# A change to a kernel

A Trainium2 kernel in raw Bass. Each change is traced through the code before it is run; then its result is given, and at the end why.

## The inputs

From the reference program:

~~~python
D_MODEL = 1024
BATCH = 1
SEQ = 512
DEPTH = 2
DEC_BATCH = 1
DEC_SEQ = 256
PAST_LEN = 128
N_MEM = 256
EPS = 1e-6
S5_WIDTH = D_MODEL // 2
S5_GROUP = 16
S5_GROUPS = S5_WIDTH // S5_GROUP
S5_STATE = 64
GLA_HEADS = 4
GLA_DV = (D_MODEL // 2) // GLA_HEADS
GLA_DK = GLA_DV // 2
GLA_RANK = 16
GLA_TAU = 16.0
GLA_CHUNK = 64
GLA_QK = GLA_HEADS * GLA_DK
GLA_V = GLA_HEADS * GLA_DV
EV_COLS = S5_WIDTH + 2 * GLA_QK + 2 * GLA_V + 2 * GLA_RANK
EV_SPLITS = (S5_WIDTH, S5_WIDTH + GLA_QK, S5_WIDTH + 2 * GLA_QK,
             S5_WIDTH + 2 * GLA_QK + GLA_V, S5_WIDTH + 2 * GLA_QK + 2 * GLA_V)
DIFF_HEADS = 8
DIFF_DK = 64
DIFF_DV = 2 * DIFF_DK
Q_BLOCK = 128
X_HEADS = 4
X_DH = D_MODEL // X_HEADS
D_FF = 4 * D_MODEL
N_EVEN = (DEPTH + 1) // 2
N_ODD = DEPTH // 2
kernel_name = "hybrid_s5_gla_diffattn_encoder"
~~~

The reference program's inputs, by name, type and shape:

~~~text
x_prompt: float32 [1, 512, 1024]
x_sample: float32 [1, 256, 1024]
mem_prompt: float32 [1, 256, 1024]
mem_sample: float32 [1, 256, 1024]
norm_mix: float32 [2, 1024]
norm_cross: float32 [2, 1024]
norm_mem: float32 [2, 1024]
norm_mlp: float32 [2, 1024]
ev_w_in: float32 [1, 1024, 2080]
ev_w_out: float32 [1, 1024, 1024]
s5_lambda_re: float32 [1, 2, 32, 64]
s5_lambda_im: float32 [1, 2, 32, 64]
s5_log_step: float32 [1, 2, 32]
s5_b_re: float32 [1, 2, 32, 64, 16]
s5_b_im: float32 [1, 2, 32, 64, 16]
s5_c_re: float32 [1, 2, 32, 16, 64]
s5_c_im: float32 [1, 2, 32, 16, 64]
s5_d: float32 [1, 32, 16]
s5_w_glu: float32 [1, 512, 512]
gla_w_gate: float32 [1, 2, 16, 256]
gla_b_gate: float32 [1, 2, 256]
gla_norm: float32 [1, 128]
od_w_in: float32 [1, 1024, 3072]
od_w_out: float32 [1, 1024, 1024]
diff_q_norm: float32 [1, 64]
diff_k_norm: float32 [1, 64]
diff_lambda_q1: float32 [1, 64]
diff_lambda_k1: float32 [1, 64]
diff_lambda_q2: float32 [1, 64]
diff_lambda_k2: float32 [1, 64]
diff_norm: float32 [1, 128]
x_w_q: float32 [2, 1024, 1024]
x_w_kv: float32 [2, 1024, 2048]
x_w_o: float32 [2, 1024, 1024]
x_q_norm: float32 [2, 256]
x_k_norm: float32 [2, 256]
mlp_w1: float32 [2, 1024, 4096]
mlp_w2: float32 [2, 4096, 1024]
~~~

## The kernel

This version passes the check below. Parts that the changes do not touch are left out, as marked.

~~~python
import math
from collections import deque
from contextlib import ExitStack
from itertools import zip_longest
import numpy as np
import concourse.bass as bass
from concourse import mybir
F32 = mybir.dt.float32
F32R = mybir.dt.float32r
U8 = mybir.dt.uint8
ALU = mybir.AluOpType
ACT = mybir.ActivationFunctionType
AX = mybir.AxisListType
P = 128
D = 1024
KT = D // P
TP, TS = 512, 256
# ... lines 18 to 60 left out
WT = {}
for _n in WT_ORDER:
    WT[_n] = sum({"din": 24, "kv0": 16, "kv1": 16, "ev": 17}.get(_p, 8) for _p in WT_ORDER[:WT_ORDER.index(_n)])
class Signal:
    def __init__(self, ctx, nc, name):
        self.sem = ctx.enter_context(nc.semaphore(name))
# ... lines 67 to 69 left out
    def take(self, n):
        self.base += n
        return self.base - n
class Chain:
    def __init__(self, sig):
        self.sig = sig
# ... lines 76 to 86 left out
    def __call__(self, ins):
        ins.then_inc(self.sig.sem, 1)
        if self.reg is None:
            self.n += 1
            self.eng.wait_ge(self.sig.sem, self.sig.base + self.n)
        else:
            self.in_loop += 1
            self.eng.wait_ge(self.sig.sem, self.reg * self.per + (self.sig.base + self.n + self.in_loop))
# ... lines 95 to 97 left out
def build(nc, params, x_in, mem_in, wt_in, wglu_in, wgate_in, bc_in, tab_in, u_dram, y_dram, k_dram, v_dram, qk_dram, vog_dram,
          lr_dram, out):
    ctx = ExitStack()
    with ctx:
        def sb(name, shape, dt=F32, on=ctx):
            return on.enter_context(nc.sbuf_tensor(name, shape, dt))
        def sig(name):
            return Signal(ctx, nc, name)
# ... lines 106 to 108 left out
        ps = ctx.enter_context(nc.psum_tensor("ps", [P, 8, 512], F32))
# ... lines 110 to 115 left out
        dchain = sig("dchain")
        achain = sig("achain")
        dve_chain, act_chain = Chain(dchain), Chain(achain)
# ... lines 119 to 121 left out
        over = ExitStack()
# ... lines 123 to 126 left out
        over = ExitStack()
# ... lines 128 to 130 left out
        in_hP = sb("in_hP", [P, KT, TP], F32R)
        in_lP = sb("in_lP", [P, KT, TP], F32R)
        def mixer_in():
# ... lines 134 to 137 left out
            in_h, in_l = mix_h, mix_l
# ... lines 139 to 194 left out
            wh, wr, td, tf = sig("m_wh"), sig("m_wr"), sig("m_td"), sig("m_tf")
            p_in, p_out = sig("m_pin"), sig("m_pout")
            zeros = sig("m_zeros")
            sqd, acd, ssum, sroot, an, ah, ar = (sig(f"m_{n}") for n in ("sqd", "acd", "ssum", "sroot", "an", "ah", "ar"))
            dec_ready = sig("m_dec")
            ud, t_v, vt_done, vt_ready, cl_ready, lag_done, rt_copied, rt_ready, m_loaded = (sig(f"m_{n}") for n in (
                "ud", "tv", "vtd", "vtr", "cl", "lag", "rtc", "rtr", "ml"))
            bu_done, st_ready, y_done, yg_ready = (sig(f"m_{n}") for n in ("bu", "st", "yd", "ygr"))
            vtile, vcopied = sig("m_vt"), sig("m_vc")
            ul = [sig(f"m_ul{i}") for i in range(2)]
            meml, msq, msum, mroot, man, mah, mar = (sig(f"m_mem{n}") for n in ("l", "sq", "sum", "root", "an", "ah", "ar"))
            parked = [sig(f"m_park{i}") for i in range(3)]
            v_parked = [sig(f"m_vpark{i}") for i in range(2)]
# ... lines 208 to 221 left out
            def cmul(dr, di, ar_, ai, br, bi, t, conj=False, done=None):
# ... lines 223 to 226 left out
                nc.vector.tensor_tensor(dr, t[0], t[1], ALU.add if conj else ALU.subtract)
                if conj:
                    last = nc.vector.tensor_tensor(di, t[3], t[2], ALU.subtract)
                else:
                    last = nc.vector.tensor_tensor(di, t[3], t[2], ALU.add)
# ... lines 232 to 235 left out
            def load_weight(eng, n):
                eng.dma_start(wraw[:, n % NRAW, :, :], wt_in[WT["ev"] + n].rearrange("p (k n) -> p k n", k=KT)).then_inc(wl[n % NRAW].sem, 16)
            def load_next(eng, n):
                if n + NRAW < NT:
                    load_weight(eng, n + NRAW)
                else:
                    m = n + NRAW - NT
                    eng.dma_start(wraw[:, n % NRAW, :, :], wt_in[WT["kv0"] + KV_ORDER[m]].rearrange("p (k n) -> p k n", k=KT))\
# ... lines 244 to 279 left out
            def pe_tile(pe, n, b=None):
# ... lines 281 to 287 left out
                for z, (lo, hi) in enumerate(((0, TP), (TP, T))):
                    if n >= 1:
                        pe.wait_ge(tf.sem, 2 * n - 1 + z)
                    if n == NAT and z == 0:
                        for j, (w_, x_) in enumerate(((whi[:, n % NHI], in_h), (whi[:, n % NHI], in_l), (wlo[:, n % NRAW], in_h))):
# ... lines 293 to 299 left out
                        last.then_inc(td.sem, 1)
                        continue
                    for k in range(KT):
# ... lines 303 to 308 left out
                        for j, (w_, x_) in enumerate(((whi[:, n % NHI], in_h), (whi[:, n % NHI], in_l), (wlo[:, n % NRAW], in_h))):
                            last = nc.tensor.matmul(ps[0:m, z, 0:hi - lo], w_[:, k, 0:m], x_[:, k, lo:hi],
                                                    start=(k == 0 and j == 0), stop=(k == KT - 1 and j == 2))
                    last.then_inc(td.sem, 1)
# ... lines 313 to 377 left out
            def high(a, n):
# ... lines 379 to 381 left out
                if n >= NAT + NHI:
                    a.wait_ge(td.sem, 2 * (n - NHI + 1))
                nc.scalar.activation(whi[:, n % NHI, :, :], wraw[:, n % NRAW, :, :], ACT.Copy).then_inc(wh.sem, 1)
            def act_tile(a, n, b=None):
                high(a, n + NHI - 1)
                for z, (lo, hi) in enumerate(((0, TP), (TP, T))):
                    a.wait_ge(td.sem, 2 * n + 1 + z)
# ... lines 389 to 432 left out
            def act_mem(a, k):
                a.wait_ge(man.sem, k + 1)
                nc.scalar.activation(in_hP[:, k, :], mbuf[k % len(mbuf)], ACT.Copy).then_inc(mah.sem, 1)
# ... lines 436 to 469 left out
            def dve_cl(v, b, parts=(0, 1)):
# ... lines 471 to 477 left out
                for i in parts:
                    nc.vector.tensor_tensor(cl[:, i], cb[0], qb[i], ALU.mult)
                    dve_chain(nc.vector.tensor_tensor(tmp, cb[1], qb[1 - i], ALU.mult))
                    last = nc.vector.tensor_tensor(cl[:, i], cl[:, i], tmp, ALU.subtract if i else ALU.add)
# ... lines 482 to 485 left out
            def dve_rot(v, b):
# ... lines 487 to 496 left out
                dve_chain(nc.vector.tensor_tensor(o[1], o[1], four[1], ALU.add))
            def dve_rt(v, b):
                v.wait_ge(rt_copied.sem, b + 1)
                for q in range(4):
                    last = nc.vector.tensor_tensor(rt[:, 2 * q:2 * q + 2, SC - 1, :], dd[:, GB * b + 2 * q:GB * b + 2 * q + 2, :], lag0[q], ALU.add)
                last.then_inc(rt_ready.sem, 1)
            def dve_input(v, b):
# ... lines 504 to 512 left out
                nc.vector.tensor_tensor(g3(z_[0]), t_[0], t_[1], ALU.add)
                dve_chain(nc.vector.tensor_tensor(g3(z_[1]), t_[3], t_[2], ALU.subtract))
            def dve_scan(v, b):
                er, ei = rot[0][:, :, :], rot[1][:, :, :]
                v.wait_ge(dec_ready.sem, b + 1)
                for i in range(2):
                    ins = nc.vector.tensor_tensor_scan(out=z_[i], data0=dec, data1=z_[i], initial=0.0, op0=ALU.mult, op1=ALU.add)
# ... lines 520 to 526 left out
            def dve_states(v, b):
                for i, op in ((0, ALU.subtract), (1, ALU.add)):
# ... lines 529 to 534 left out
            def dve_mem_root(v):
                bank, to = ps[:, 4, :], ymem[:, :]
                v.wait_ge(mroot.sem, 1)
                dve_chain(nc.vector.scalar_tensor_tensor(bank, bank, float(D * EPS), to, ALU.add, ALU.mult))
                dve_chain(nc.vector.scalar_tensor_tensor(bank, bank, -0.5 / D, to, ALU.mult, ALU.mult))
                dve_chain(nc.vector.scalar_tensor_tensor(to, bank, 1.5, to, ALU.add, ALU.mult))
# ... lines 541 to 547 left out
            def dve_mem_residue(v, k):
                v.wait_ge(mah.sem, k + 1)
                nc.vector.tensor_tensor(in_lP[:, k, :], mbuf[k % len(mbuf)], in_hP[:, k, :].bitcast(F32), ALU.subtract).then_inc(mar.sem, 1)
            TILES = [(6, 7), (8, 9, 10), (11, 12, 13), (14, 15, 16)]
            with nc.Block() as block:
# ... lines 553 to 606 left out
                def _(pe):
                    pe.wait_ge(zeros.sem, 1)
                    pe_zeros()
                    for i in range(4):
                        pe.wait_ge(acd.sem, i + 1)
                        nc.tensor.matmul(ps[:, 2, :], ones, pair[i][:, 0:512], start=(i == 0), stop=(i == 3))
                        last = nc.tensor.matmul(ps[:, 3, 0:TS], ones, pair[i][:, 512:T], start=(i == 0), stop=(i == 3))
# ... lines 614 to 643 left out
                    for k in range(KT):
                        pe.wait_ge(mar.sem, k + 1)
                        for j, (w_, x_) in enumerate(((whi[:, 3], in_hP), (whi[:, 3], in_lP), (wlo[:, NT % NRAW], in_hP))):
# ... lines 647 to 650 left out
                def _(a):
# ... lines 652 to 677 left out
                    high(a, 1)
                    for k in range(KT):
                        a.wait_ge(an.sem, k + 1)
                        nc.scalar.activation(in_h[:, k, :], x[:, k, :], ACT.Copy).then_inc(ah.sem, 1)
# ... lines 682 to 723 left out
                def _(v):
# ... lines 725 to 730 left out
                    ts(S["kk"], S["zi"], 1.0 / (2 * math.pi), MAGIC, ALU.mult, ALU.add)
                    ts(S["kk"], S["kk"], -MAGIC, None, ALU.add)
                    dve_chain(nc.vector.scalar_tensor_tensor(S["r"], S["kk"], -TWO_PI_HI, S["zi"], ALU.mult, ALU.add))
                    dve_chain(nc.vector.scalar_tensor_tensor(S["r"], S["kk"], -TWO_PI_LO, S["r"], ALU.mult, ALU.add))
# ... lines 735 to 738 left out
                    ts(S["cos"], S["t0"], -2.0, 1.0, ALU.mult, ALU.add)
                    tt(S["lbr"], S["mag"], S["cos"], ALU.mult)
                    tt(S["lbi"], S["mag"], S["sin"], ALU.mult)
                    ts(S["nr"], S["lbr"], -1.0, None, ALU.add)
                    tt(S["t0"], pcol("lre"), pcol("lre"), ALU.mult)
                    tt(S["t1"], pcol("lim"), pcol("lim"), ALU.mult)
                    tt(S["den"], S["t0"], S["t1"], ALU.add)
# ... lines 746 to 749 left out
                    for i in range(4):
                        v.wait_ge(sqd.sem, 2 * i + 2)
                        nc.vector.tensor_tensor(pair[i], square[2 * i % 4], square[2 * i % 4 + 1], ALU.add).then_inc(acd.sem, 1)
# ... lines 753 to 766 left out
                    dve_chain(nc.vector.scalar_tensor_tensor(bank, bank, float(D * EPS), y0, ALU.add, ALU.mult))
                    dve_chain(nc.vector.scalar_tensor_tensor(bank, bank, -0.5 / D, y0, ALU.mult, ALU.mult))
                    dve_chain(nc.vector.scalar_tensor_tensor(y0, bank, 1.5, y0, ALU.add, ALU.mult))
# ... lines 770 to 772 left out
                    for k in range(KT):
                        v.wait_ge(ah.sem, k + 1)
                        nc.vector.tensor_tensor(in_l[:, k, :], x[:, k, :], in_h[:, k, :].bitcast(F32), ALU.subtract).then_inc(ar.sem, 1)
# ... lines 776 to 852 left out
                    dve_mem_residue(v, 6)
                    dve_mem_residue(v, 7)
                    low_tail(v, 1)
                    dve_chain.close()
            fs.close()
            return mem[:, :, :], ymem[:, :], mem_reload
        def trunk_tail(mem, ymem, mem_reload):
            NHI = 4
            LO = {"P": 0, "S": TP}
            N = {"P": TP, "S": TS}
# ... lines 863 to 881 stand in the diff
            over.close()
            ring = {g: sb(f"ring{g}", [P, 2, N[g]], on=fl) for g in "PS"}
            acc = {g: sb(f"acc{g}", [P, N[g]], on=fl) for g in "PS"}
            ones64_r = sb("ones64_r", [P, P], F32R, on=fl)
            y = {g: sb(f"y{g}", [P, N[g]], on=fl) for g in "PS"}
            rq = {g: sb(f"rq{g}", [P, XH * BL[g]], on=fl) for g in "PS"}
            at = sb("at", [P, 2, 512], on=fl)
            half = ring["P"][:, 1, :]
            nones = sb("nones", [P, P], on=fl)[:, :]
            dist = sb("dist", [P, DIST], on=fl)
            st = sb("st", [P, 2, 8], on=fl)
            lam = sb("lam", [P, 8], on=fl)
            def part(g, lo, k, n):
                return R[g][:, lo:lo + k * n].rearrange("p (k n) -> p k n", k=k)
            qx = {g: part(g, 0, KT, N[g]) for g in "PS"}
            km = {g: part(g, KT * N[g], KT, 256) for g in "PS"}
            vm = {g: part(g, KT * N[g] + 2048, 2, D) for g in "PS"}
            dq = {g: part(g, 0, KT, N[g]) for g in "PS"}
            dk = {g: part(g, KT * N[g], KT, N[g]) for g in "PS"}
            dv = {g: part(g, 2 * KT * N[g], BL[g], D) for g in "PS"}
            ktmp = part("P", 10240, 4, TP).rearrange("p (r j) n -> p r j n", r=2)
            vtmp = sb("vtmp", [P, 2, TP], on=fl)
# ... lines 904 to 912 left out
            gset = {"A": R["S"][:, 0:3072], "B": xf[:, 0:3072]}
            state_ = part("S", 3072, 2, 1024).rearrange("p z (c e) -> p z c e", e=DV)
            wglu = part("S", 3072, 4, 512)
            gm = R["S"][:, 5120:5632]
            gluP = [R["P"][:, 8704 + 512 * i:9216 + 512 * i] for i in range(3)] + [R["S"][:, 5632:6144]]
            eglu = [gset["A"][:, 768 * i:768 * i + 768] for i in range(2)]
            gluS = [gset["A"][:, 1536 + 256 * i:1792 + 256 * i] for i in range(2)]
            koT = at
            lr = dist[0:32, 0:T]
            wg = acc["P"][0:32, :].rearrange("p (z n) -> p z n", z=2)
            masks = acc["S"]
            ga = sb("ga", [P, 2, 2, 8], on=fl)
            def fbuf(g, h):
                if g == "S":
                    return ring["S"][:, 0, :], ring["S"][:, 1, :], y["S"][:, :]
                return tuple(gset["A"][:, 512 * i:512 * i + 512] for i in range(3 * (h % 2), 3 * (h % 2) + 3))
            wl = wl_tail
            wh, wr, td = wh_tail, wr_tail, td_tail
            tf = [sig(f"tf{i}") for i in range(2)]
            gs = {g: {n: sig(f"{n}_{g}") for n in ("sqd", "sql", "acd", "ssum", "sroot", "snew", "an", "ah", "ar", "ap", "hx",
                                                   "qad", "tqd", "vtr", "vcp", "kvl", "kad", "ksc")} for g in "PS"}
            gs["F"] = {n: sig(f"{n}_F") for n in ("sqd", "ssum", "sroot", "snew", "an")}
            sc_done, neg, expd, prob, tr, trc, outd, ofree = (sig(f"att_{n}") for n in (
                "sc", "neg", "exp", "prob", "tr", "trc", "out", "ofree"))
            lam_a, disl = sig("lam_a"), sig("disl")
            stored = sig("stored")
            lrl, yl, mkl = sig("lrl"), sig("yl"), sig("mkl")
            qkl, ogl, xl = ({g: sig(f"{n}_{g}") for g in "PS"} for n in ("qkl", "ogl", "xl"))
            glud, glx, gle, gld = sig("glud"), sig("glx"), sig("gle"), sig("gld")
            zd, ein, eout, din, dout, krd, qrd, ktd, ktr, scd, scr, kvd, wrd, ood, oor, fsig = (sig(f"gla_{n}") for n in (
                "zd", "ein", "eout", "din", "dout", "krd", "qrd", "ktd", "ktr", "scd", "scr", "kvd", "wrd", "ood", "oor", "fsig"))
            kout, vout = ([sig(f"{n}{i}") for i in range(2)] for n in ("kout", "vout"))
            def cols(g, lo=0, n=None):
                return slice(LO[g] + lo, LO[g] + lo + (N[g] if n is None else n))
            class Stat:
                def __init__(self, g, mat, n, width, to):
                    self.g, self.mat, self.n, self.width, self.to, self.bank, self.lo = g, mat, n, width, to, 2, 0
                    z = gs[g]
                    self.root, self.new = z["sroot"].take(1) + 1, z["snew"].take(1) + 1
                    self.sum = None if mat is None else z["ssum"].take(1) + 1
                    self.use, self.half, self.free = None, None, None
            class Norm:
                def __init__(self, g, gain, src=None, root=None, stat=True):
                    z = gs[g]
                    self.g, self.gain, self.src = g, gain, x[:, :, cols(g)] if src is None else src
                    self.root = y[g] if root is None else root
                    self.loaded = None
                    if stat:
                        self.sq, self.ac = z["sqd"].take(KT), z["acd"].take(KT - 1)
                        self.stat = Stat(g, ones, N[g], D, self.root)
                        self.stat.half = half if g == "P" else None
                    self.an, self.ah, self.ar = z["an"].take(KT), z["ah"].take(KT), z["ar"].take(KT)
# ... lines 965 to 967 left out
                def ready(self, k):
                    return gs[self.g]["ar"].sem, self.ar + k + 1
            class Up:
                def __init__(self, g):
                    self.hx = gs[g]["hx"].take(KT)
                    self.m = {}
                def ready(self, k):
                    m = self.m[k]
                    return tf[m % 2].sem, m // 2 + 1
            class Cross:
                def __init__(self, g, layer):
                    self.g, self.layer = g, layer
                    self.halves = N[g] // 256
                    self.n = XH * self.halves
                    self.b = sc_done.take(self.n)
                    for s_ in (neg, expd, prob, tr, trc, outd):
                        s_.take(self.n)
                    self.ob = ofree.take(self.n)
                    self.kv = gs[g]["kvl"].take(32) + 32
                def ready(self, k):
                    return ofree.sem, self.ob + (k // 2) * self.halves + self.halves
            class Diff:
                def __init__(self, g):
# ... lines 991 to 993 left out
                    self.b = sc_done.take(self.n)
                    for s_ in (neg, expd, prob, tr, trc, outd):
                        s_.take(self.n)
                    self.ob = ofree.base
                    self.sq = z["sqd"].take(DH)
                    self.an, self.ah, self.ar = z["an"].take(DH), z["ah"].take(DH), z["ar"].take(DH)
                    self.stats = []
                    for h in range(DH):
                        self.stats.append(Stat(g, ones, N[g], 128, y[g]))
                        self.stats[h].use = (z["an"], self.an + h + 1)
                def ready(self, k):
                    return gs[self.g]["ar"].sem, self.ar + k + 1
# ... lines 1006 to 1009 left out
            class Gla:
                def __init__(self, g):
                    z = gs[g]
                    self.g, self.ah, self.ar, self.an = g, z["ah"].take(KT), z["ar"].take(KT), gs["F"]["an"].take(GH)
                    self.sq = gs["F"]["sqd"].take(GH)
                    self.stats = [Stat("F", ones, N[g], DV, fbuf(g, h)[2]) for h in range(GH)]
# ... lines 1016 to 1022 left out
                def ready(self, k):
                    return gs[self.g]["ar"].sem, self.ar + k + 1
# ... lines 1025 to 1030 left out
            class Unit:
                def __init__(self, i, g, t, set_, lo):
                    self.i, self.g, self.t, self.n, self.C = i, g, t, N[g], N[g] // CH
                    b = [gset[set_][:, lo + j * N[g]:lo + (j + 1) * N[g]] for j in range(6)]
                    self.gate, self.qrel, self.krel = (b[0], b[3]), (b[1], b[4]), (b[2], b[5])
            class Memory:
                def __init__(self, layer, ready):
                    z = gs["P"]
                    self.kind, self.g, self.w0, self.ready, self.n, self.layer = "mem", "P", WT[f"kv{layer}"], ready, 2 * KT, layer
                    self.rhs, self.norm, self.up = (in_h["P"], in_l["P"]), None, None
                    self.sq, self.kad, self.ksc = z["sqd"].take(KT), z["kad"].take(XH), z["ksc"].take(XH)
                    self.vtr, self.vcp = z["vtr"].take(KT), z["vcp"].take(KT)
                    self.stats = [Stat("P", ones, TP, 256, y["P"]) for _ in range(XH)]
                    for h in range(XH):
# ... lines 1045 to 1055 stand in the diff
                        half = XH // 2 * BL[g]
                        self.stats = [Stat(g, None, half, 256, rq[g][:, half * j:half * j + half]) for j in range(2)]
                        for j, s_ in enumerate(self.stats):
                            s_.use, s_.lo = (z["snew"], s_.new), half * j
                    if kind == "qkv":
                        self.sq, self.sl = z["sqd"].take(16), z["sql"].take(16)
                        self.ap = z["ap"].take(16)
                        self.stats = [Stat(g, ones64_r[:, :], N[g], 64, y[g]) for _ in range(16)]
                        for i in range(16):
                            self.stats[i].use = (z["ap"], self.ap + i + 1)
                            self.stats[i].bank = 2 if i % 2 == 0 else 6
                        self.vtr, self.vcp = z["vtr"].take(KT), z["vcp"].take(KT)
# ... lines 1068 to 1100 left out
            class Mlp:
                def __init__(self, g, layer, first, last):
                    self.order = []
                    for f in range(FB):
                        up = Up(g)
                        u = Product("up", g, WT[f"up{layer}{f}"], first.ready, up=up)
                        d = Product("res", g, WT[f"dn{layer}{f}"], up.ready, rhs=(hid_h[g], hid_l[g]), norm=last if f == FB - 1 else None)
# ... lines 1108 to 1115 left out
            def attach(first, steps):
                for j, st_ in enumerate(steps):
                    if first + j < len(slots):
                        slots[first + j][1].extend(st_)
                    else:
                        assert first + j == len(slots)
# ... lines 1122 to 1136 left out
            m1 = Memory(1, n1.ready)
# ... lines 1138 to 1161 left out
            run(Product("res", "S", WT["eo"], gl["S"].ready, norm=nS))
            nP = Norm("P", "cross0")
            later([], *norm_steps(nS, PAIRS))
            run(Product("res", "P", WT["eo"], gl["P"].ready, norm=nP))
            q = Product("q", "S", WT["q0"], nS.ready)
            later(*norm_steps(nP, FINE))
            run_q(q)
            qp = Product("q", "P", WT["q0"], nP.ready)
# ... lines 1170 to 1177 left out
            run(Product("res", "S", WT["o0"], a.ready, norm=nS))
            later([], *norm_steps(nS, PAIRS))
            nP = Norm("P", "mlp0")
            run(Product("res", "P", WT["o0"], ap_.ready, norm=nP))
# ... lines 1182 to 1189 left out
            qkv = Product("qkv", "S", WT["din"], nS1.ready, n=24)
# ... lines 1191 to 1200 left out
            run(Product("res", "S", WT["dout"], dS.ready, norm=nS))
            later([], *norm_steps(nS, PAIRS))
            mP.run(6)
            q = Product("q", "S", WT["q1"], nS.ready)
# ... lines 1205 to 1213 left out
            run(Product("res", "S", WT["o1"], a.ready, norm=nS))
            later([], [], [], *norm_steps(nS, ONES))
            qkv = Product("qkv", "P", WT["din"], nP1.ready, n=24)
# ... lines 1217 to 1224 left out
            run(Product("res", "P", WT["dout"], dP.ready, norm=nP))
            later([], *norm_steps(nP, FINE))
            mS.run(10)
            qp = Product("q", "P", WT["q1"], nP.ready)
# ... lines 1229 to 1235 left out
            run(Product("res", "P", WT["o1"], ap_.ready, norm=nP))
# ... lines 1237 to 1244 left out
            for prod, i, m in tiles:
                if prod.kind == "res" and prod.w0 == WT[f"dn1{FB - 1}"]:
# ... lines 1247 to 1257 left out
            def load_weights(sp, n):
                prod, i, m = tiles[n]
                sp.wait_ge(td.sem, n - NRAW + 1)
                sp.dma_start(wraw[:, ws(n), :, :], wt_in[prod.w0 + i].rearrange("p (k n) -> p k n", k=KT)).then_inc(wl[ws(n)].sem, 16)
            def store(sp, m):
# ... lines 1263 to 1280 left out
                sp.dma_start(out.rearrange("(k p) t -> p k t", p=P)[:, i, cols(g)], x[:, i, cols(g)]).then_inc(stored.sem, 16)
# ... lines 1282 to 1287 left out
            def high(a, n):
                a.wait_ge(wl[ws(n)].sem, 16 * (n // NRAW + 1))
                if n >= NHI:
                    a.wait_ge(td.sem, n - NHI + 1)
# ... lines 1292 to 1294 left out
                nc.vector.tensor_tensor(wlo[:, ws(n), :, :], wraw[:, ws(n), :, :],
                                        whi[:, (n + 3) % NHI, :, :].bitcast(F32), ALU.subtract).then_inc(wr.sem, 1)
            pe_last = [None]
            def pe_bank(pe, s):
                if pe_last[0] is not None:
                    pe.wait_ge(*pe_last[0])
                pe_last[0] = s
            def pe_tile(pe, t):
                prod, i, m = t
                pe.wait_ge(wr.sem, m + 1)
                if m >= 2:
# ... lines 1306 to 1311 stand in the diff
                    for j, (w_, x_) in enumerate(((w_h, h_), (w_h, l_), (w_l, h_))):
                        last = nc.tensor.matmul(ps[:, m % 2, 0:N[prod.g]], w_[:, k, :], x_[:, k, :],
                                                start=(k == 0 and j == 0), stop=(k == KT - 1 and j == 2))
                last.then_inc(td.sem, 1)
            def pe_post(pe, t):
                prod, i, m = t
                g, z = prod.g, gs[prod.g]
                if prod.kind == "q" and i % 2 == 1:
                    h = i // 2
                    if h % 2 == 0:
# ... lines 1322 to 1355 left out
            def pe_nstat(pe, nm):
# ... lines 1357 to 1360 left out
                nc.tensor.matmul(ps[:, nm.stat.bank, 0:N[nm.g]], ones if nm.stat.half is None else nones, acc[nm.g][:, :],
# ... lines 1362 to 1407 left out
            def pe_diff_scores(pe, a, qkv_, t):
# ... lines 1409 to 1414 left out
                if t < a.n:
# ... lines 1416 to 1419 left out
                    for zz in range(2):
                        rows = slice(64 * zz, 64 * zz + 64)
                        last = nc.tensor.matmul(ps[:, 3 + zz, 0:N[g]], dq[g][rows, h, b * P:(b + 1) * P], dk[g][rows, h, :],
                                                start=True, stop=True)
                    last.then_inc(sc_done.sem, 1)
            def pe_diff(pe, a, qkv_, t):
# ... lines 1426 to 1447 left out
                if a.last(t - 4):
# ... lines 1449 to 1451 left out
                    nc.tensor.matmul(ps[:, 2, 0:N[g]], ones, ring[g][:, 0, :], start=True, stop=True).then_inc(z["ssum"].sem, 1)
            act_y = {"P": None, "S": None, "F": None}
            def act_stat(a, s, ready=None):
                z = gs[s.g]
                a.wait_ge(*(ready or (z["ssum"].sem, s.sum)))
# ... lines 1457 to 1473 left out
            def act_tile(a, t):
                prod, i, m = t
                g, z, b = prod.g, gs[prod.g], m % 2
                acc_ps = ps[:, b, 0:N[g]]
                if prod.kind == "res":
                    if prod.norm is not None:
                        a.wait_ge(tf[b].sem, m // 2 + 1)
                        act_square(a, prod.norm, i, x[:, i, cols(g)])
                elif prod.kind == "mem":
                    h, j = i % KT // 2, i % 2
                    a.wait_ge(td.sem, m + 1)
# ... lines 1485 to 1500 left out
                elif prod.kind == "q":
                    a.wait_ge(td.sem, m + 1)
# ... lines 1503 to 1506 left out
                elif prod.kind == "qkv":
                    a.wait_ge(td.sem, m + 1)
# ... lines 1509 to 1523 left out
                elif prod.kind == "up":
                    a.wait_ge(td.sem, m + 1)
                    act_chain(nc.scalar.activation(acc_ps, acc_ps, ACT.Relu))
                    act_chain(nc.scalar.activation(acc_ps, acc_ps, ACT.Square))
                    nc.scalar.activation(hid_h[g][:, i, :], acc_ps, ACT.Copy).then_inc(z["hx"].sem, 1)
# ... lines 1529 to 1534 left out
            def act_fin(a, nm, lo, hi):
                z = gs[nm.g]
                if lo == 0 and nm.after is not None:
                    a.wait_ge(td.sem, nm.after.last + 1)
                for k in range(lo, hi):
                    a.wait_ge(z["an"].sem, nm.an + k + 1)
                    nc.scalar.activation(in_h[nm.g][:, k, :], ring[nm.g][:, k % 2, :], ACT.Copy).then_inc(z["ah"].sem, 1)
# ... lines 1542 to 1572 left out
            def act_diff_copy(a, d_, t):
                g, z = d_.g, gs[d_.g]
                if 0 <= t - 2 < d_.n:
# ... lines 1576 to 1579 left out
                    nc.scalar.activation(at[:, q_ % 2, 0:N[g]], ps[:, 5, 0:N[g]], ACT.Copy).then_inc(trc.sem, 1)
                if d_.last(t - 3):
                    h = (t - 3) // BL[g]
                    a.wait_ge(outd.sem, d_.b + t - 2)
                    nc.scalar.activation(ring[g][:, 0, :], ps[:, 6 + h % 2, 0:N[g]], ACT.Square).then_inc(z["sqd"].sem, 1)
                if d_.last(t - 4):
                    act_stat(a, d_.stats[(t - 4) // BL[g]])
                if d_.last(t - 5):
                    h = (t - 5) // BL[g]
                    a.wait_ge(z["an"].sem, d_.an + h + 1)
                    nc.scalar.activation(in_h[g][:, h, :], ring[g][:, 1, :], ACT.Copy).then_inc(z["ah"].sem, 1)
            def dve_stat(v, s):
                z, bank, to = gs[s.g], ps[:, s.bank, s.lo:s.lo + s.n], s.to[:, 0:s.n]
                v.wait_ge(z["sroot"].sem, s.root)
                if s.half is not None:
                    dve_chain(nc.vector.scalar_tensor_tensor(bank, bank, -float(s.width * EPS), s.half, ALU.add, ALU.mult))
                    nc.vector.scalar_tensor_tensor(to, bank, 1.5, to, ALU.add, ALU.mult).then_inc(z["snew"].sem, 1)
                    v.wait_ge(z["snew"].sem, s.new)
                    return
                dve_chain(nc.vector.scalar_tensor_tensor(bank, bank, float(s.width * EPS), to, ALU.add, ALU.mult))
                dve_chain(nc.vector.scalar_tensor_tensor(bank, bank, -0.5 / s.width, to, ALU.mult, ALU.mult))
                nc.vector.scalar_tensor_tensor(to, bank, 1.5, to, ALU.add, ALU.mult).then_inc(z["snew"].sem, 1)
                v.wait_ge(z["snew"].sem, s.new)
            def dve_sum(v, nm, i):
                z, g = gs[nm.g], nm.g
                if i < 1:
                    return
                v.wait_ge(z["sqd"].sem, nm.sq + i + 1)
                if i >= 2:
                    v.wait_ge(z["acd"].sem, nm.ac + i - 1)
                nc.vector.tensor_tensor(acc[g][:, :], ring[g][:, 0, :] if i == 1 else acc[g][:, :], ring[g][:, i % 2, :], ALU.add)\
                    .then_inc(z["acd"].sem, 1)
            def dve_tile(v, t):
                prod, i, m = t
                g, z, b = prod.g, gs[prod.g], m % 2
                if prod.kind == "res":
# ... lines 1616 to 1621 stand in the diff
                        if i == KT - 1:
                            dve_sum(v, prod.norm, i)
                elif prod.kind == "qkv" and i < 16:
                    v.wait_ge(z["sqd"].sem, prod.sq + i + 1)
                    nc.vector.tensor_tensor(sq_l[g][:, i % 2, :], ring[g][:, i % 2, :], sq_h[g][:, :].bitcast(F32), ALU.subtract)                        .then_inc(z["sql"].sem, 1)
                elif prod.kind == "mem" and i < KT and i % 2 == 1:
                    v.wait_ge(z["sqd"].sem, prod.sq + i + 1)
                    nc.vector.tensor_tensor(ring[g][:, 1, :], ring[g][:, 0, :], ring[g][:, 1, :], ALU.add).then_inc(z["kad"].sem, 1)
                elif prod.kind == "up":
                    v.wait_ge(z["hx"].sem, prod.up.hx + i + 1)
                    nc.vector.tensor_tensor(hid_l[g][:, i, :], ps[:, b, 0:N[g]], hid_h[g][:, i, :].bitcast(F32), ALU.subtract)\
                        .then_inc(tf[b].sem, 1)
            def dve_post(v, t, between=()):
# ... lines 1635 to 1653 left out
                if prod.kind == "q" and i % 2 == 1:
                    v.wait_ge(z["sqd"].sem, prod.sq + i + 1)
                    nc.vector.tensor_tensor(ring[g][:, 1, :], ring[g][:, 0, :], ring[g][:, 1, :], ALU.add).then_inc(z["qad"].sem, 1)
# ... lines 1657 to 1661 left out
                if prod.kind == "qkv" and i >= 16:
                    v.wait_ge(z["vtr"].sem, prod.vtr + i - 15)
                    nc.vector.tensor_copy(dv[g][:, :, (i - 16) * P:(i - 15) * P], ps[:, 5, 0:N[g]].rearrange("p (b n) -> p b n", n=P))\
# ... lines 1665 to 1674 left out
            def dve_fin(v, nm, lo, hi):
                g, z = nm.g, gs[nm.g]
                for k in range(lo, hi):
                    v.wait_ge(z["ah"].sem, nm.ah + k + 1)
                    nc.vector.tensor_tensor(in_l[g][:, k, :], ring[g][:, k % 2, :], in_h[g][:, k, :].bitcast(F32), ALU.subtract)\
# ... lines 1680 to 1699 left out
            def dve_cross_out(v, a, t):
                g = a.g
                if 0 <= t - 2 < a.n:
# ... lines 1703 to 1708 left out
                    dve_chain(nc.vector.tensor_copy(in_h[g][:, 2 * h:2 * h + 2, to], src))
                    nc.vector.tensor_tensor(in_l[g][:, 2 * h:2 * h + 2, to], src, in_h[g][:, 2 * h:2 * h + 2, to].bitcast(F32),
                                            ALU.subtract).then_inc(ofree.sem, 1)
            def dve_diff_prob(v, d_, t):
                g, z = d_.g, gs[d_.g]
                if 0 <= t - 1 < d_.n:
# ... lines 1715 to 1724 left out
                    nc.vector.scalar_tensor_tensor(vtmp[:, q_ % 2, 0:N[g]], e_[:, 1, :], s_[:, 7:8], e_[:, 0, :], ALU.mult, ALU.add)\
                        .then_inc(prob.sem, 1)
                if d_.last(t - 5):
                    h = (t - 5) // BL[g]
                    dve_stat(v, d_.stats[h])
                    nc.vector.scalar_tensor_tensor(ring[g][:, 1, :], ps[:, 6 + h % 2, 0:N[g]], gains[:, 1:2], y[g][:, :], ALU.mult, ALU.mult)\
                        .then_inc(z["an"].sem, 1)
            def dve_diff_max(v, d_, t):
                g, z = d_.g, gs[d_.g]
                keys = N[g]
# ... lines 1735 to 1751 left out
            def dve_diff_out(v, d_, t):
                g, z = d_.g, gs[d_.g]
                if d_.last(t - 5):
                    h = (t - 5) // BL[g]
                    v.wait_ge(z["ah"].sem, d_.ah + h + 1)
                    nc.vector.tensor_tensor(in_l[g][:, h, :], ring[g][:, 1, :], in_h[g][:, h, :].bitcast(F32), ALU.subtract)\
                        .then_inc(z["ar"].sem, 1)
            def pe_glu(pe, o, k):
# ... lines 1760 to 1766 left out
                for n_, (b, lo, w) in enumerate(((3, 0, TP // SC), (4, TP // SC, TS // SC))):
# ... lines 1768 to 1773 left out
            def act_glu(a, o, k):
# ... lines 1775 to 1782 left out
                nc.scalar.activation(e_[:, TP:T], ps[:, b + 1, 0:TS], ACT.Exp, scale=-1.0).then_inc(glx.sem, 1)
# ... lines 1784 to 1786 left out
            def dve_glu(v, o, k):
# ... lines 1788 to 1791 left out
                    v.wait_ge(gs["S"]["ah"].sem, gl["S"].ah + o - 1)
                for to, lo, w in ((gluP[o], 0, TP // SC), (gluS[o % 2], TP // SC, TS // SC)):
# ... lines 1794 to 1832 left out
            def pe_gla(pe, u, k):
                i, g, t = u.i, u.g, u.t
                if k == 0:
# ... lines 1836 to 1841 left out
                    for z in range(2):
                        nc.tensor.matmul(ps[:, 3 + z, 0:u.n], wg[:, z, t * P:(t + 1) * P], lr[:, cols(g)], start=True, stop=True)\
# ... lines 1844 to 1889 left out
            def act_gla_post(a, u, k):
                if k != 1:
                    return
                for z in range(2):
# ... lines 1894 to 1897 left out
                    nc.scalar.activation(u.qrel[z], u.gate[z], ACT.Exp, scale=1.0 / 16).then_inc(dout.sem, 1)
            def dve_masks(v, u):
# ... lines 1900 to 1906 left out
                for hh in range(2):
                    last = nc.vector.tensor_tensor(u.krel[hh], scT[hh][:, 0, 0:u.n], scT[hh][:, 1, 0:u.n], ALU.add)
                last.then_inc(scr.sem, 1)
            def dve_gla(v, u, k):
                i, C = u.i, u.C
                if k == 1:
                    if i == 3:
                        v.wait_ge(ood.sem, 2)
                    for z in range(2):
                        v.wait_ge(zd.sem, 2 * i + z + 1)
                        col = COLS["bgate"][0] + 2 * z + u.t
                        ins = nc.vector.tensor_scalar(u.gate[z], ps[:, 3 + z, 0:u.n], par[:, col:col + 1], None, ALU.add)
# ... lines 1919 to 1921 left out
                elif k == 2:
                    if u.t == 0:
                        v.wait_ge(qkl[u.g].sem, 32)
                    for z in range(2):
                        v.wait_ge(dout.sem, 2 * i + z + 1)
# ... lines 1927 to 1933 left out
                elif k == 5:
# ... lines 1935 to 1941 left out
                    for j in range(1, C - 1):
                        for z in range(2):
                            c, nx = runs[z][j - 1], runs[z][j]
                            ins = nc.vector.scalar_tensor_tensor(state_[:, z, nx, :], state_[:, z, c, :], ga[:, i % 2, z, c:c + 1], kv_ps(z, nx),
                                                                 ALU.mult, ALU.add)
# ... lines 1947 to 1951 left out
            def dve_gla_post(v, u, k):
# ... lines 1953 to 1959 left out
                for z in range(2):
                    o = slice(None, None, 1 if z == 0 else -1)
                    ins = nc.vector.tensor_tensor_scan(out=u.qrel[z][:, o], data0=gm[:, 0:u.n], data1=u.gate[z][:, o], initial=0.0,
                                                       op0=ALU.mult, op1=ALU.add)
# ... lines 1964 to 1969 left out
                for z in range(2):
# ... lines 1971 to 1973 left out
                    nc.vector.tensor_tensor(to, to, cum[:, 1 - z:C - z, ref], ALU.add)
# ... lines 1975 to 1979 left out
                        a.wait_ge(oor.sem, 2 if gl_.g == "S" else 4)
# ... lines 1981 to 2007 left out
            def act_split(a, gl_, lo, hi):
                z = gs[gl_.g]
                for k in range(lo, hi):
                    if k == 0 and gl_.after is not None:
                        a.wait_ge(td.sem, gl_.after.last + 1)
# ... lines 2013 to 2016 left out
                    nc.scalar.activation(in_h[gl_.g][:, k, :], gl_.src(k), ACT.Copy).then_inc(z["ah"].sem, 1)
            def dve_split(v, gl_, lo, hi):
                z = gs[gl_.g]
                for k in range(lo, hi):
                    v.wait_ge(z["ah"].sem, gl_.ah + k + 1)
                    nc.vector.tensor_tensor(in_l[gl_.g][:, k, :], gl_.src(k), in_h[gl_.g][:, k, :].bitcast(F32), ALU.subtract)\
                        .then_inc(z["ar"].sem, 1)
            def load_gates(a, g, n):
                a.wait_ge(ood.sem, n)
                a.dma_start(og[g], vog_dram[:, 4 * T:8 * T].rearrange("p (h t) -> p h t", h=GH)[:, :, cols(g)]).then_inc(ogl[g].sem, 16)
# ... lines 2027 to 2033 left out
                a.wait_ge(gs["S"]["ar"].sem, gl["S"].ar + KT)
                a.dma_start(x[:, 4:8, :], x_in.rearrange("(k p) t -> p k t", p=P)[:, 4:8, :]).then_inc(xl["P"].sem, 16)
            def load_x_front(a):
                a.wait_ge(ood.sem, 3)
                a.dma_start(x[:, 0:4, :], x_in.rearrange("(k p) t -> p k t", p=P)[:, 0:4, :]).then_inc(xl["S"].sem, 16)
# ... lines 2039 to 2041 left out
            with nc.Block() as block:
                @block.sync
                def _(sp):
# ... lines 2045 to 2049 left out
                    def load_qkv(g):
                        sp.dma_start(qk[g], qk_dram.rearrange("p (k t) -> p k t", k=4)[:, :, cols(g)]).then_inc(qkl[g].sem, 16)
                        sp.dma_start(vtok[g], vog_dram[:, 0:4 * T].rearrange("p (j n) -> p j n", n=GH * DV)
                                     [:, LO[g] // P:(LO[g] + N[g]) // P, :]).then_inc(qkl[g].sem, 16)
# ... lines 2054 to 2101 left out
                def _(a):
                    act_chain.start(a)
                    for n in range(2, NHI - 1):
                        high(a, n)
                    before = None
                    for n_, (t, steps) in enumerate(slots):
# ... lines 2108 to 2127 left out
                        if t is not None:
                            if t[2] + NHI - 1 < NT:
                                high(a, t[2] + NHI - 1)
# ... lines 2131 to 2156 left out
                                    a.wait_ge(gs["P"]["ar"].sem, gl["P"].ar + KT)
# ... lines 2158 to 2162 left out
                def _(v):
# ... lines 2164 to 2172 left out
                    for n_, (t, steps) in enumerate(slots):
                        if n_ == 3:
                            v.wait_ge(lam_a.sem, 3)
                            dve_chain(nc.vector.tensor_tensor(lam[:, 4:5], lam[:, 3:4], lam[:, 2:3], ALU.subtract))
                            dve_chain(nc.vector.tensor_scalar(lam[:, 5:6], lam[:, 4:5], -LAMBDA_INIT, None, ALU.add))
# ... lines 2178 to 2185 left out
                        added = t is not None and t[0].g == "S" and t[0].kind == "res" and t[1] < KT - 1 and any(
# ... lines 2187 to 2243 left out
            fl.close()
        trunk_tail(*mixer_in())
def kernel(**inputs):
# ... lines 2247 to 2251 left out
    def cols(v):
        return v.reshape(-1, P).T
# ... lines 2254 to 2257 left out
    for layer in range(DEPTH):
        for short, name in (("mix", "norm_mix"), ("cross", "norm_cross"), ("mem", "norm_mem"), ("mlp", "norm_mlp"),
                            ("xq", "x_q_norm"), ("xk", "x_k_norm")):
            put(f"{short}{layer}", cols(w[name][layer]))
# ... lines 2262 to 2276 left out
    mask[NS:, [0, TS // SC]] = 0
# ... lines 2278 to 2325 left out
~~~

## The check

Each version is built for the chip and then run in the instruction-level simulator with its race detector on. The run must end, and the outputs must be finite and agree with the reference within bounds. A version can fail by a data race, a semaphore race, a deadlock, NaN or inf, wrong values, a read of memory that it has not written, or a refusal by the build. The simulator fills memory that was never written with NaN and refuses most reads of bytes that still belong to an earlier tile. The race detector takes semaphore waits and drains, with what follows from them, as order. Queue order serves between TensorE's matmuls and transposes, except in the row-tile case below; on another engine it does not order a compute instruction's write after an earlier compute instruction's read, whatever the distance. It also counts as data races, when nothing orders them, two engines on one PSUM bank and 32-partition quadrant, reads included; two matmuls from different row tiles of one tiling mode into one bank and quadrant; and two Pool instructions in which different Q7 cores both read or both write the same 16 partitions, the cores being counted from each operand's start partition. A wait on an engine's compute instruction covers its earlier compute instructions. Most reads of SBUF or PSUM bytes last written under another tensor's name are refused, padding included.

## Change 1, to the kernel above

~~~diff
--- before.py
+++ after.py
@@ -863,19 +863,20 @@
             BL = {"P": TP // P, "S": TS // P}
             GI = {"P": 0, "S": 1}
             fl = ExitStack()
-            hid_h, hid_l, R = {}, {}, {}
+            hid_h, hid_l, hid_w, R = {}, {}, {}, {}
             for g, words in (("P", 12288), ("S", 6144)):
                 over = ExitStack()
-                hid_h[g] = sb(f"hid_h{g}", [P, KT, N[g]], F32R, on=over)
-                hid_l[g] = sb(f"hid_l{g}", [P, KT, N[g]], F32R, on=over)
+                hid = sb(f"hid_{g}", [P, KT, 2, N[g]], F32R, on=over)
+                hid_h[g], hid_l[g], hid_w[g] = hid[:, :, 0, :], hid[:, :, 1, :], hid[:, :, :, :]
                 over.close()
                 R[g] = sb(f"region_{g}", [P, words], on=fl)
             over = ExitStack()
             sb("in_S_first", [P, 3072], on=over)
             scT2 = sb("scT2", [P, 2, 512], on=over)[:, :, :]
             over.close()
-            in_h = {"P": in_hP, "S": sb("in_hS", [P, KT, TS], F32R, on=fl)}
-            in_l = {"P": in_lP, "S": sb("in_lS", [P, KT, TS], F32R, on=fl)}
+            in_S = sb("in_S", [P, 2, KT, TS], F32R, on=fl)
+            in_h = {"P": in_hP, "S": in_S[:, 0, :, :]}
+            in_l = {"P": in_lP, "S": in_S[:, 1, :, :]}
             over = ExitStack()
             sq_l = {g: sb(f"sq_l{g}", [P, 2, N[g]], F32R, on=over) for g in "PS"}
             sq_h = {g: sb(f"sq_h{g}", [P, N[g]], F32R, on=over) for g in "PS"}
@@ -1045,11 +1046,15 @@
                         self.stats[h].use = (z["ksc"], self.ksc + h + 1)
                     self.out = 64 * XH * layer
                     self.first = None
+            WIDE = {WT[n] for n in ("dn00", "dn01", "dn02", "dn03", "dout", "o0", "dn13", )}
             class Product:
                 def __init__(self, kind, g, w0, ready, n=KT, rhs=None, norm=None, up=None, layer=0):
                     z = gs[g]
                     self.kind, self.g, self.w0, self.ready, self.n = kind, g, w0, ready, n
                     self.rhs = (in_h[g], in_l[g]) if rhs is None else rhs
+                    self.wide = None
+                    if g == "S" and kind == "res" and w0 in WIDE:
+                        self.wide = hid_w[g] if rhs is not None else in_S[:, :, :, :].rearrange("p z k t -> p k z t")
                     self.norm, self.up = norm, up
                     if kind == "q":
                         self.sq, self.qa, self.tq = z["sqd"].take(KT), z["qad"].take(XH), z["tqd"].take(XH)
@@ -1306,6 +1311,16 @@
                     pe.wait_ge(tf[m % 2].sem, m // 2)
                 w_h, w_l = whi[:, (m + 3) % NHI], wlo[:, ws(m)]
                 h_, l_ = prod.rhs
+                if prod.g == "S" and prod.wide is not None:
+                    for k in range(KT):
+                        if i == 0 and prod.ready is not None:
+                            pe.wait_ge(*prod.ready(k))
+                        nc.tensor.matmul(ps[:, m % 2, :].rearrange("p (z t) -> p z t", z=2), w_h[:, k, :], prod.wide[:, k, :, :],
+                                         start=(k == 0), stop=False)
+                    for k in range(KT):
+                        last = nc.tensor.matmul(ps[:, m % 2, 0:N["S"]], w_l[:, k, :], h_[:, k, :], start=False, stop=(k == KT - 1))
+                    last.then_inc(td.sem, 1)
+                    return
                 for k in range(KT):
                     if i == 0 and prod.ready is not None:
                         pe.wait_ge(*prod.ready(k))
@@ -1616,6 +1631,8 @@
                     if prod.w0 == WT["eo"] and i % 4 == 0:
                         v.wait_ge(xl["SP"[i // 4]].sem, 16)
                     v.wait_ge(td.sem, m + 1)
+                    if g == "S" and prod.wide is not None:
+                        dve_chain(nc.vector.tensor_tensor(x[:, i, cols(g)], ps[:, b, TS:2 * TS], x[:, i, cols(g)], ALU.add))
                     nc.vector.tensor_tensor(x[:, i, cols(g)], ps[:, b, 0:N[g]], x[:, i, cols(g)], ALU.add).then_inc(tf[b].sem, 1)
                     if prod.norm is not None:
                         dve_sum(v, prod.norm, i - 1)
~~~

### Trace

1. The diff, hunk by hunk.
- Hunk 1a: `hid_h[g]` and `hid_l[g]` become strided views of one tensor `hid_{g}` of shape [P, KT, 2, N[g]], and `hid_w[g]` is the whole of it.
- Hunk 1b: `in_hS` and `in_lS` become the halves of one `in_S` of shape [P, 2, KT, TS].
- Hunk 2: adds the set `WIDE` and `Product.wide`, an operand for S "res" products.
- Hunk 3: a new branch in `pe_tile` writes all 512 columns of bank `m % 2`, then adds the low-weight term into columns 0:256. It keeps `td` at one increment.
- Hunk 4: `dve_tile` gains an add from columns 256:512 through `dve_chain`, before the old add that raises `tf[b]`.

2. Space and addresses of hid. For S, 8·2·256·4 = 16384 bytes replace 8192 + 8192. For P, 8·2·512·4 = 32768 bytes replace two tensors of 16384. `over.close()` follows, then `region_{g}` (24576 or 49152 bytes) is laid over. The footprint is the same: words 0:4096 of R["S"] and 0:8192 of R["P"]. Only the order inside it changes.

3. Does the new interleaving let a hid write hit a live R tensor? For S, `hid_h[:, i]` now starts at word 512·i, so i = 7 lands at 3584, where `km["S"]` (words 2048:4096) lay. The up tiles follow the S product with `o0` or `o1`, whose k waits need every cross output (`ofree` at `ob + (k//2)*halves + halves`, k = 7 meaning all four heads). ACT writes hid only after `a.wait_ge(td.sem, m + 1)` for the up tile, hence after that product on PE. The scores and value matmuls precede it. The union of bytes equals the old union, and this gate precedes the first of them.

4. Does block f+1 overwrite hid under the down product of block f? Its first hid write waits for `td` of a later tile. The wide branch puts its increment on the last matmul of the tile; the Trainium skill states that MATMULs start and complete in program order, so this increment covers every wide matmul before it. Closed.

5. Space and overlays of in_S. It takes 2·8·256·4 = 16384 bytes, as the two tensors did. `in_S_first` (12288 bytes) and `scT2` (4096) lie under it as before. z = 0 occupies bytes 0:8192 and z = 1 bytes 8192:16384, so every (half, k) keeps its address. `in_h["S"][:, k, :]` now indexes a view; `state_` and `dk` are views indexed likewise, and `.bitcast(F32)` is already applied to such slices.

6. Which products become wide? The condition is `g == "S" and kind == "res" and w0 in WIDE`: the four dn0 blocks, `dn13`, `dout` and `o0`. With `rhs=(hid_h[g], hid_l[g])` the operand is `hid_w["S"]`; `dout` and `o0` pass no rhs and get the rearranged `in_S`. `Memory` objects also enter `pe_tile` without the attribute `wide`, but they have g = "P" and `prod.g == "S" and` stops first. In `dve_tile` the test sits in the "res" branch, reached by Product objects.

7. Shapes. `prod.wide[:, k, :, :]` is [128, 2, 256] in both cases: steps 256 and 1 in hid, 2048 and 1 in in_S. Partitions come from dim 0 alone. Streamed columns total 512, the limit of one matmul, and the output is [128, 2, 256] within one 2 KiB bank. `in_S` and `hid` are F32R, as the old operands were. The output view is contiguous.

8. Arithmetic by hand, tile i = 0, even m, bank 0. k = 0 with start clears the bank's bits and writes columns 0:256 with w_h·h and 256:512 with w_h·l. k = 1 to 7 add on both halves, their bits being set. Then eight w_l·h matmuls with start=False add on 0:256. Bank sum: (w_h·h + w_l·h) left, w_h·l right. The two DVE adds give x + all three terms, the same as before apart from rounding order.

9. Is the missing stop on columns 256:512 a fault? Only the last low matmul carries stop, over columns 0:256. The Trainium skill's PSUM page says that `last_mm` has no observable effect on hardware and that bits follow `first_mm` and writes. The data in 256:512 is complete when `td` rises.

10. Operand readiness. At i = 0 the first loop waits `prod.ready(k)` for each k = 0..7; later tiles and the low loop follow on the PE queue.
- `up.ready` waits `tf`, raised by DVE after writing `hid_l[:, k]`. That DVE instruction first waited `hx`, raised after `hid_h[:, k]`.
- Cross: `in_h` is written under `dve_chain`, then `in_l` raises `ofree`.
- Diff: `ar` follows `ah`.
Each wait therefore covers both z halves, which a wide matmul now reads together at its first step. For hid, this is where an early wide read of l would have failed; the wait covers it.
Weights: `wr >= m + 1` is raised by the subtraction that reads whi, so both copies are ready.

11. Bank reuse. For m >= 2, PE waits `tf[m % 2] >= m // 2`. With m = 2 that is one increment, by tile 0, now on the second add. The first add has completed by then, because `dve_chain` waits on its own increment. A later narrow tile in the bank starts with start=True and needs nothing from 256:512. Do PE and DVE meet in bank b? Both adds follow `td >= m + 1`, and tile m + 1 uses the other bank.

12. DVE add on x. First add: reads PSUM 256:512 and x, writes x[:, i, S columns]. `dve_chain(...)` raises and waits, so the second add sees the new x and the write-after-write is ordered. One PSUM input plus one SBUF input is legal, in fp32. `act_square` waits `tf[b] >= m//2 + 1`, raised only by the second add, so it never sees the half sum. Chain counts are advanced by the call itself, as in `dve_stat`.

13. The left-out body of `added` and `dve_post` may move the call of `dve_tile`; the printed pair of adds stays inside one branch. Waits per `tf` and `td` count stay one per tile, so no count shifts and no cycle is added.

14. Weighing. No printed line shows a fault. The riskiest access is the DVE read of columns 256:512, closed by `v.wait_ge(td.sem, m + 1)` before it and the `tf` increment after the second add. Remaining doubt: whether the build and the simulator accept the 3-D matmul operands and a group stopped over half its columns. The forecast is a pass.

Verdict before the run: it passes the check (chance of passing: 87 in 100).

### Result

The version passed the check.

## Why change 1 passed

A near version failed with a data race:

~~~text
PsumBankConflict: PSUM bank conflict (core 0): DVE READ(ps) and the earlier PE WRITE(ps) both use PSUM bank 0, partitions 0-31, and nothing orders them: the earlier instruction is PE instruction #3432 and engine DVE is only synchronized with PE instructions through #3424.
Prior Instruction I-5987 :  PE Matmult out=[dt.float32@ps_set:[[4096, 128], [1, 256]]] in=[dt.float32r@in_S_set+1792:[[4096, 128], [1, 256]], dt.float32r@wlo_set+1920:[[5120, 128], [1, 128]]] start_tensor_calc=False stop_tensor_calc=True tile_size=(128, 128) tile_position=(0, 0)  update:S[td]++1
[cut]
~~~

From that version to this one:

~~~diff
--- before.py
+++ after.py
@@ -931,5 +931,4 @@
             wh, wr, td = wh_tail, wr_tail, td_tail
             tf = [sig(f"tf{i}") for i in range(2)]
-            high_d = sig("high_d")
             gs = {g: {n: sig(f"{n}_{g}") for n in ("sqd", "sql", "acd", "ssum", "sroot", "snew", "an", "ah", "ar", "ap", "hx",
                                                    "qad", "tqd", "vtr", "vcp", "kvl", "kad", "ksc")} for g in "PS"}
@@ -1057,5 +1056,4 @@
                     if g == "S" and kind == "res" and w0 in WIDE:
                         self.wide = hid_w[g] if rhs is not None else in_S[:, :, :, :].rearrange("p z k t -> p k z t")
-                        self.high = high_d.take(n)
                     self.norm, self.up = norm, up
                     if kind == "q":
@@ -1318,7 +1316,6 @@
                         if i == 0 and prod.ready is not None:
                             pe.wait_ge(*prod.ready(k))
-                        first = nc.tensor.matmul(ps[:, m % 2, :].rearrange("p (z t) -> p z t", z=2), w_h[:, k, :], prod.wide[:, k, :, :],
-                                                 start=(k == 0), stop=False)
-                    first.then_inc(high_d.sem, 1)
+                        nc.tensor.matmul(ps[:, m % 2, :].rearrange("p (z t) -> p z t", z=2), w_h[:, k, :], prod.wide[:, k, :, :],
+                                         start=(k == 0), stop=False)
                     for k in range(KT):
                         last = nc.tensor.matmul(ps[:, m % 2, 0:N["S"]], w_l[:, k, :], h_[:, k, :], start=False, stop=(k == KT - 1))
@@ -1634,8 +1631,7 @@
                     if prod.w0 == WT["eo"] and i % 4 == 0:
                         v.wait_ge(xl["SP"[i // 4]].sem, 16)
+                    v.wait_ge(td.sem, m + 1)
                     if g == "S" and prod.wide is not None:
-                        v.wait_ge(high_d.sem, prod.high + i + 1)
                         dve_chain(nc.vector.tensor_tensor(x[:, i, cols(g)], ps[:, b, TS:2 * TS], x[:, i, cols(g)], ALU.add))
-                    v.wait_ge(td.sem, m + 1)
                     nc.vector.tensor_tensor(x[:, i, cols(g)], ps[:, b, 0:N[g]], x[:, i, cols(g)], ALU.add).then_inc(tf[b].sem, 1)
                     if prod.norm is not None:
~~~

The place most easily broken is the new DVE add that reads `ps[:, b, TS:2 * TS]`. The wide matmuls finish those columns, but PE then goes on writing columns 0:256 of the same bank with eight `w_l` matmuls. The line that keeps this right is `v.wait_ge(td.sem, m + 1)`, placed before both adds; `td` rises only from the last low matmul. Reuse of the bank is closed by `tf[b]`, raised by the second add alone, after `dve_chain` has waited for the first.

The near version raised `high_d` from the last wide matmul, let the first add start on that, and waited on `td` only before the second add. The message reports DVE reading `ps` bank 0 while synchronized with PE only through #3424; the unordered PE write is #3432. The gap of 8 equals the eight low matmuls, and the named write, `[1, 256]` from `in_S_set+1792` (k = 7) with `stop_tensor_calc=True`, is the last of them. The reading columns are likely 256:512, disjoint from the written 0:256, yet the check counts bank and quadrant. The Trainium skill's PSUM page says the same of the chip: collisions occur at disjoint columns too. The near version on a chip: not run.

The trace in hindsight. The forecast was right. Step 11 decided it, by asking whether PE and DVE meet in bank b and closing it with `td >= m + 1`; step 14 named the same read as the riskiest. One detail of step 11 is false: `m` counts all the tiles of this part of the kernel, and the printed order runs the `eo` products before any wide one, so tile 0 has no second add. The argument holds where tile m - 2 is wide. Step 4's claim that the first hid write of the next block waits for "a later tile" rests on the left-out order inside `Mlp`, and step 13 rests on the left-out `dve_post`. For this build and simulator, the pass settles step 14's doubts: the 3-D matmul operands were accepted, and so was a group whose stop covers only columns 0:256.

To carry over. When one PSUM bank holds two column halves finished at different times, check that the first read from another engine waits for the last matmul into the whole bank and quadrant, not only for the half it reads, or that the matmuls still to come into that bank and quadrant wait for that read.
